# A change to a kernel

A Trainium2 kernel in raw Bass for eight cores. Each change is traced through the code before it is run; then its result is given, and at the end why.

## The inputs

From the reference program:

~~~python
D_MODEL = 1024
BATCH = 8
SEQ = 2048
DEPTH = 1
DEC_BATCH = 128
DEC_SEQ = 8
PAST_LEN = 16384
MIX_WIDTH = D_MODEL
SGU_WIDTH = MIX_WIDTH // 2
SGU_GROUPS = 8
SGU_GROUP_DIM = SGU_WIDTH // SGU_GROUPS
SGU_CHUNK = 128
RET_WIDTH = MIX_WIDTH - SGU_WIDTH
RET_HEADS = 4
RET_DK = RET_WIDTH // RET_HEADS
RET_DV = RET_WIDTH // RET_HEADS
RET_CHUNK = 128
ROPE_THETA = 10000.0
PLE_DIM = 256
RMS_EPS = 1e-6
LN_EPS = 1e-5
IN_WIDTH = 3 * SGU_WIDTH + RET_HEADS * (2 * RET_DK + 2 * RET_DV)
def setup_inputs(seed: int = 0) -> dict:
    key = jax.random.key(seed)
    ks = jax.random.split(key, 16)
    f32 = jnp.float32
    nrm = lambda k, shape, s: jax.random.normal(k, shape, f32) * s
    return {
        "x_prompt": nrm(ks[0], (BATCH, SEQ, D_MODEL), 1.0),
        "x_sample": nrm(ks[1], (DEC_BATCH, DEC_SEQ, D_MODEL), 1.0),
        "state_ret": nrm(ks[2], (DEPTH, DEC_BATCH, RET_HEADS, RET_DK, RET_DV), 0.5),
        "p_prompt": nrm(ks[3], (DEPTH, BATCH, SEQ, PLE_DIM), 1.0),
        "p_sample": nrm(ks[4], (DEPTH, DEC_BATCH, DEC_SEQ, PLE_DIM), 1.0),
        "w_in": nrm(ks[5], (DEPTH, D_MODEL, IN_WIDTH), D_MODEL ** -0.5),
        "w_out": nrm(ks[6], (DEPTH, MIX_WIDTH, D_MODEL), MIX_WIDTH ** -0.5),
        "norm_pre": 1.0 + nrm(ks[7], (DEPTH, D_MODEL), 0.05),
        "norm_post": 1.0 + nrm(ks[8], (DEPTH, D_MODEL), 0.05),
        "sgu_w": nrm(ks[9], (DEPTH, SGU_GROUPS, SGU_CHUNK, SGU_CHUNK), SGU_CHUNK ** -0.5),
        "sgu_b": 1.0 + nrm(ks[10], (DEPTH, SGU_GROUPS, SGU_CHUNK), 0.1),
        "sgu_ln": 1.0 + nrm(ks[11], (DEPTH, SGU_WIDTH), 0.05),
        "ret_gn": 1.0 + nrm(ks[12], (DEPTH, RET_HEADS * RET_DV), 0.05),
        "w_ple_proj": nrm(ks[13], (DEPTH, PLE_DIM, D_MODEL), PLE_DIM ** -0.5),
        "w_ple_gate": nrm(ks[14], (DEPTH, D_MODEL, D_MODEL), D_MODEL ** -0.5),
    }
~~~

## The kernel

This version passes the check below. Parts that the changes do not touch are left out, as marked.

~~~python
import numpy as np
from contextlib import ExitStack
import concourse.bass as bass
import concourse.mybir as mybir
from concourse.bass_utils import run_bass_kernel_spmd
F32 = mybir.dt.float32
BF16 = mybir.dt.bfloat16
ALU = mybir.AluOpType
AF = mybir.ActivationFunctionType
NCORES = 8
D = 1024
SEQ = 2048
NCH = 16
INW = 3584
PLE = 256
PAST = 16384
RMS_EPS = 1e-6
LN_EPS = 1e-5
GAM = [1.0 - 2.0 ** (-5.0 - h) for h in range(4)]
NSLOT = 4
SPOS = 7
NPOS = NCH + 1
TILE = list(range(NCH))
TILE.insert(SPOS, NCH)
SU, SV, SG, ZQ, ZK, ZV, RG = 0, 1, 2, 3, 4, 5, 6
Z_ORDER = ([(p, ZQ) for p in range(4)] + [(p, ZK) for p in range(4)] + [(p, SV) for p in range(4)]
# ... lines 27 to 29 left out
Z_AT = {b: i for i, b in enumerate(Z_ORDER)}
Z_DONE = {SU: "z_su", SV: "z_sv", SG: "z_sg", ZQ: "z_q", ZK: "z_k", ZV: "z_v", RG: "z_rg"}
Z_FREE = {SU: "su", SV: "sv", SG: "sg", ZQ: "rotq", ZK: "rotk", ZV: "vb", RG: "g2"}
W_BLOCKS = [ZQ, ZK, SV, SU, ZV, RG, SG]
CF = {}
# ... lines 35 to 39 left out
CF_W = _off
def _host_consts():
    cf = np.zeros((128, CF_W), np.float32)
    def put(name, arr):
        o, w = CF[name]
        cf[:, o:o + w] = np.asarray(arr, np.float64).reshape(128, w).astype(np.float32)
# ... lines 46 to 64 left out
    def rope(pos):
        ang = pos.astype(np.float64)[:, None] * inv[None, :]
        c, s = np.cos(ang), np.sin(ang)
        return np.concatenate([c, c, -s, s], axis=1).astype(np.float32)
    rope_all = np.concatenate([rope(np.arange(SEQ)).reshape(NCH, 128, 256), rope(PAST + t8)[None]], axis=0)
    return cf, np.ascontiguousarray(rope_all)
NSTG = 7
STG_NAMES = ([("w", nb, c) for nb in W_BLOCKS[:5] for c in range(4)] + ["wsT"]
             + [("w", nb, c) for nb in W_BLOCKS[5:] for c in range(4)])
PLAIN_NAMES = [("wout", k) for k in range(8)] + [("wgate", k) for k in range(8)] + [("wple", k) for k in range(2)] + ["wsTs"]
SLOT_OF = {n: i % NSTG for i, n in enumerate(STG_NAMES)}
SLOT_OF.update({n: (len(STG_NAMES) + 2 + i) % 5 for i, n in enumerate(PLAIN_NAMES)})
SLOT_LIST = [[n for n in STG_NAMES + PLAIN_NAMES if SLOT_OF[n] == i] for i in range(NSTG)]
SLOT_USE = {n: j + 1 for names in SLOT_LIST for j, n in enumerate(names)}
W_AT = {(nb, c): 4 * i + c + 1 for i, nb in enumerate(W_BLOCKS) for c in range(4)}
PLAIN_AT = {n: 29 + (i // 2) for i, n in enumerate(PLAIN_NAMES[:18])}
XT_USE0 = len(SLOT_LIST[4]) - 3
def prompt_tiles(pos):
    return pos + 1 if pos < SPOS else pos
def build_program():
    nc = bass.Bass("TRN2", target_bir_lowering=False, dynamic_dma_scratch_size=1024)
    def din(name, shape):
        return nc.dram_tensor(name, list(shape), F32, kind="ExternalInput").ap()
    def dout(name, shape):
        return nc.dram_tensor(name, list(shape), F32, kind="ExternalOutput").ap()
# ... lines 90 to 92 left out
    st_in = din("st", [16, 4, 128, 128])
# ... lines 94 to 110 left out
    st = ExitStack()
    with st:
        def sb(name, shape, dt=F32):
            return st.enter_context(nc.sbuf_tensor("s_" + name, list(shape), dt))
        def psum(name, shape, dt=F32):
            return st.enter_context(nc.psum_tensor("ps_" + name, list(shape), dt))
# ... lines 117 to 124 left out
        dd = sb("dd", [128, 4, 128])
# ... lines 126 to 133 left out
        mhalf = sb("mhalf", [128, 4])
        X = [sb("x%d" % i, [128, D]) for i in range(NSLOT)]
        A = [sb("xt%d" % i, [128, 8, 128], BF16) for i in range(NSLOT)]
        QK = [sb("qk%d" % i, [128, 8, 128], BF16) for i in range(NSLOT)]
        VX = [sb("vx%d" % i, [128, 512], BF16) for i in range(NSLOT)]
        KRB = [sb("kr%d" % i, [128, 512], BF16) for i in range(NSLOT)]
        SUB = [sb("su%d" % i, [128, 512]) for i in range(NSLOT)]
        PT = [sb("pt%d" % i, [128, 2, 128], BF16) for i in range(NSLOT)]
        RP = [sb("rope%d" % i, [128, 256]) for i in range(NSLOT)]
        QR = [sb("qr%d" % i, [128, 512], BF16) for i in range(NSLOT)]
        VB = [sb("vb%d" % i, [128, 512], BF16) for i in range(2)]
        VH = [sb("vh%d" % i, [128, 512], BF16) for i in range(2)]
        SC = [sb("sc%d" % i, [128, 4, 128], BF16) for i in range(2)]
        TMP = [sb("tmp%d" % i, [128, 512]) for i in range(6)]
        BA = [sb("ba%d" % i, [128, 1024]) for i in range(2)]
# ... lines 149 to 151 left out
        ZZ = psum("z", [128, 1024])
        TT = psum("t", [128, 512])
        GG = psum("g", [128, 2560])
        PTv = TT[:].bitcast(BF16).rearrange("p (k n) -> p k n", k=8)
        def sems(eng, names):
            return {n: st.enter_context(nc.semaphore(eng + "_" + n)) for n in names.split()}
        pe_s = sems("pe", "xt z_su z_sv z_sg z_q z_k z_v z_rg qkt qt7 sc u o sgu mxt out x1t gate ple si so su7 tout tple tx1 tgate")
        act_s = sems("act", "sq xta wa vb sv su sg g2 qk qk7 sbf mx dump x1 th s0a so tsq tx1a tth")
        dve_s = sems("dve", "ident xtd wd rotq rotk st6 mv svn vx sc S gst gmv ot mixa d x1 x1b th y vm km s1 sgb wsT wsTs td tx1 tx1b tg ty")
        pool_s = sems("pool", "mhalf ms rstd rms e2 dd qr kr vh ve rs sgm mixb gve grs ms2 rstd2 pt xt s0p vx7 tms")
        d_stg = [st.enter_context(nc.semaphore("d_stg%d" % i)) for i in range(NSTG)]
        d_x = [st.enter_context(nc.semaphore("d_x%d" % i)) for i in range(NSLOT)]
        d_rp = [st.enter_context(nc.semaphore("d_rp%d" % i)) for i in range(NSLOT)]
        d_y = [st.enter_context(nc.semaphore("d_y%d" % i)) for i in range(NSLOT)]
        d_st = [st.enter_context(nc.semaphore("d_st%d" % i)) for i in range(5)]
        d_ss = [st.enter_context(nc.semaphore("d_ss%d" % i)) for i in range(5)]
        d_c = sems("dma", "ld_ident ld_cf ld_gT ld_gln ld_gn ld_bT ld_gpost ld_p st_v st_sp st_yt0 st_yt1")
        def cfs(name):
            o, w = CF[name]
            return cf[:, o:o + w]
        def h4(ap):
            return ap.rearrange("p (h n) -> p h n", h=4)
        def flat(ap):
            return ap.rearrange("p k n -> p (k n)")
        stg = [stage[:, i * 1024:(i + 1) * 1024] for i in range(4)] + [xst[:], BA[0][:], BA[1][:]]
        stb = stage[:].bitcast(BF16)
        S0f = [stage[:, i * 512:(i + 1) * 512] for i in range(3)] + [SUB[2][:], SUB[3][:]]
        S0b = [stb[:, 3072 + i * 512:3584 + i * 512] for i in range(4)]
        KRS = stb[:, 5120:5632]
        VM = stb[:, 5632:7680].rearrange("p (b h n) -> p b h n", b=4, h=4)
        KM = [QR[2][:], QR[3][:], stb[:, 7680:8192], KRS]
        def sl(pos):
            return pos % NSLOT
        def zb(pos, nb):
            i = Z_AT[pos, nb] % 2
            return ZZ[:, i * 512:(i + 1) * 512]
        def gb(i):
            return GG[:, i * 512:(i + 1) * 512]
        def kr_of(pos):
            return KRS if pos == SPOS else KRB[sl(pos)][:]
        def su_of(pos):
            return SUB[pos if pos < 4 else pos % 2][:]
        def qr_of(pos):
            return QR[pos if pos < 4 else pos % 2][:]
        def tq(pos):
            i = (2 * pos) % 6 if pos < 4 else 0
            return TMP[i], TMP[i + 1]
        def tk(pos):
            i = (2 * pos + 2) % 6 if pos < 4 else 2
            return TMP[i], TMP[i + 1]
        def tsv(pos):
            return TMP[(4, 5, 0, 1)[pos] if pos < 4 else 3 if pos == SPOS else 0]
        def tot(pos):
            return TMP[(2, 4, 0, 2)[pos] if pos < 4 else 5]
        def tg2(pos):
            return TMP[(3, 5, 1, 3)[pos] if pos < 4 else 4]
        def tsg(pos):
            return TMP[(4, 5, 0, 1)[pos] if pos < 4 else 2]
        def bd(pos):
            return BA[pos % 2 if pos < 4 else 0]
        def bth(pos):
            return BA[pos % 2 if pos < 4 else 1]
        def sc_(pos, a, b):
            return stat[sl(pos)][:, a:b]
        def ssq(pos):
            return sc_(pos, 0, 1)
        def ms(pos):
            return sc_(pos, 1, 2)
        def rstd(pos):
            return sc_(pos, 2, 3)
        def rms(pos):
            return sc_(pos, 3, 4)
        def e2(pos):
            return sc_(pos, 4, 8)
        def gve(pos):
            return sc_(pos, 8, 12)
        def grs(pos):
            return sc_(pos, 12, 16)
        def ssq2(pos):
            return sc_(pos, 16, 17)
        def ms2(pos):
            return sc_(pos, 17, 18)
        def rstd2(pos):
            return sc_(pos, 18, 19)
        def mv(pos):
            return sc_(pos, 25, 27)
        def ve(pos):
            return sc_(pos, 27, 28)
        def rs(pos):
            return sc_(pos, 28, 29)
        def x_count(pos):
            return 16 * (pos // NSLOT + 1)
        OB = {0: 4, 1: 0, 2: 1, 3: 4}
        def ob(pos):
            return OB[pos] if pos < 4 else 4
        def og(pos):
            return 2 * (pos % 2) if pos < 4 else 0
        def pg(pos):
            return (0, 2, 0, 2)[pos] if pos < 4 else 2
        def sp_program(e):
# ... lines 252 to 264 left out
            def w_chunk(nb, c):
                i = SLOT_OF["w", nb, c]
                src = w_in.rearrange("(k p) n -> p k n", p=128)[:, 2 * c:2 * c + 2, nb * 512:(nb + 1) * 512]
                free_slot(("w", nb, c))
                e.dma_start(out=stg[i].rearrange("p (k n) -> p k n", k=2), in_=src).then_inc(d_stg[i], 16)
            def plain(name, src, p=128, cols=1024):
                i = SLOT_OF[name]
                free_slot(name)
                e.dma_start(out=stg[i][0:p, 0:cols], in_=src).then_inc(d_stg[i], 16)
            def x_load(pos):
                if pos >= NSLOT:
                    e.wait_ge(d_y[sl(pos)], x_count(pos - NSLOT))
                e.dma_start(out=X[sl(pos)][:], in_=x_d[TILE[pos]]).then_inc(d_x[sl(pos)], 16)
            def rope_load(pos):
                if pos >= NSLOT:
                    e.wait_ge(dve_s["rotk"], pos - NSLOT + 1)
                e.dma_start(out=RP[sl(pos)][:], in_=rope_d[TILE[pos]]).then_inc(d_rp[sl(pos)], 16)
            def xT_load(pos):
                if pos == 4:
                    e.wait_ge(dve_s["wsTs"], 1)
                else:
                    e.wait_ge(pool_s["xt"], pos - 4)
                e.dma_start(out=xst[:], in_=xT_d[TILE[pos]]).then_inc(d_stg[4], 16)
            def p_load(pos):
                if pos > 0:
                    e.wait_ge(pool_s["pt"], pos)
                e.dma_start(out=pst[:], in_=pT_d[TILE[pos]]).then_inc(d_c["ld_p"], 16)
            def y_store(pos):
                e.wait_ge(dve_s["y"], pos + 1)
                dst = ys if pos == SPOS else yp[TILE[pos] * 128:(TILE[pos] + 1) * 128, :]
                e.dma_start(out=dst, in_=X[sl(pos)][:]).then_inc(d_y[sl(pos)], 16)
            def state_load(f):
                i = f % 5
                if f == 0:
                    e.wait_ge(wd, 37)
                    e.wait_ge(wa, 37)
                if f == 3:
                    e.wait_ge(dve_s["mixa"], 4)
                if 5 <= f < 21:
                    b = f - 5
                    e.wait_ge(act_s["s0a"] if b % 2 == 0 else pool_s["s0p"], b // 2 + 1)
                if f >= 21:
                    e.wait_ge(d_ss[i], 16 * len([b for b in range(f - 20) if (16 + b) % 5 == i]))
                if f < 16:
                    src = st_in[f].rearrange("h d e -> d h e")
                else:
                    gi, h = (f - 16) // 4, f % 4
                    src = st_in[4 * gi:4 * gi + 4, h].rearrange("b d e -> d b e")
                e.dma_start(out=h4(S0f[i]), in_=src).then_inc(d_st[i], 16)
            def state_store(b):
                i = (16 + b) % 5
                e.wait_ge(dve_s["s1"], b + 1)
                gi, h = b // 4, b % 4
                e.dma_start(out=ss_out[4 * gi:4 * gi + 4, h].rearrange("b d e -> d b e"), in_=h4(S0f[i])).then_inc(d_ss[i], 16)
            e.dma_start(out=cf[:, 0:128], in_=cf_d[:, 0:128]).then_inc(d_c["ld_ident"], 16)
            x_load(0)
# ... lines 321 to 374 left out
            for pos in range(5, NPOS):
# ... lines 376 to 384 left out
                    rope_load(pos + 3)
                if pos + 1 < NPOS:
                    p_load(pos + 1)
                if pos == SPOS - 1:
                    for f in range(5):
                        state_load(f)
                if pos == SPOS:
                    for f in range(5, 9):
                        state_load(f)
                if pos > SPOS:
                    for b in range(3 * (pos - SPOS - 1), min(16, 3 * (pos - SPOS - 1) + 1)):
                        state_store(b)
                if pos > 5:
                    y_store(u - 1)
                if pos == SPOS:
                    for f in range(9, 20):
                        state_load(f)
                if pos > SPOS:
                    b0 = 3 * (pos - SPOS - 1)
# ... lines 404 to 423 left out
        def pe_program(e):
# ... lines 425 to 469 left out
            def q7tr():
                e.wait_ge(act_s["x1"], SPOS - 1)
                e.wait_ge(pool_s["qr"], SPOS + 1)
                for h in range(4):
                    m = e.transpose(out=PTv[:, h, :], in_=qr_of(SPOS)[:, h * 128:(h + 1) * 128], identity=identb[:])
                m.then_inc(pe_s["qt7"], 1)
            def k7tr():
                e.wait_ge(pool_s["kr"], SPOS + 1)
                for h in range(4):
                    m = e.transpose(out=PTv[:, 4 + h, :], in_=KRS[:, h * 128:(h + 1) * 128], identity=identb[:])
                m.then_inc(pe_s["qkt"], 1)
            def scores(pos):
                e.wait_ge(act_s["qk"], pos + 1)
                g = h4(gb(2))
                for h in range(4):
                    m = e.matmul(out=g[:, h, :], lhsT=QK[sl(pos)][:, 4 + h, :], rhs=QK[sl(pos)][:, h, :], start=True, stop=True)
                m.then_inc(pe_s["sc"], 1)
            def uu(pos):
                e.wait_ge(pool_s["vh"], pos + 1)
                g = h4(gb(3))
                kr = KRB[sl(pos)]
                for h in range(4):
                    m = e.matmul(out=g[:, h, :], lhsT=kr[:, h * 128:(h + 1) * 128], rhs=VH[pos % 2][:, h * 128:(h + 1) * 128], start=True, stop=True)
                m.then_inc(pe_s["u"], 1)
            def oo(pos):
                t = TILE[pos]
                e.wait_ge(dve_s["sc"], pos + 1)
                if t > 0:
                    e.wait_ge(act_s["sbf"], t)
                o4 = h4(gb(ob(pos)))
                for h in range(4):
                    m = e.matmul(out=o4[:, h, :], lhsT=SC[pos % 2][:, h, :], rhs=VB[pos % 2][:, h * 128:(h + 1) * 128], start=True, stop=(t == 0))
                    if t > 0:
                        m = e.matmul(out=o4[:, h, :], lhsT=QK[sl(pos)][:, h, :], rhs=Sbf[t % 2][:, h, :], start=False, stop=True)
                m.then_inc(pe_s["o"], 1)
# ... lines 505 to 515 left out
            def mixtr(pos):
                e.wait_ge(dve_s["mixa"], pos + 1)
                e.wait_ge(pool_s["mixb"], pos + 1)
                for h in range(4):
                    e.transpose(out=PTv[:, h, :], in_=VX[sl(pos)][:, h * 128:(h + 1) * 128], identity=identb[:])
                for h in range(4):
                    m = e.transpose(out=PTv[:, 4 + h, :], in_=KRB[sl(pos)][:, h * 128:(h + 1) * 128], identity=identb[:])
                m.then_inc(pe_s["mxt"], 1)
            def out_half(pos, n):
                if n == 0:
                    e.wait_ge(act_s["mx"], pos + 1)
                for k in range(8):
                    if pos == 0 and n == 0:
                        e.wait_ge(wd if k % 2 == 0 else wa, PLAIN_AT["wout", k])
                    m = e.matmul(out=gb(og(pos) + n), lhsT=A[sl(pos)][:, k, :], rhs=wout[:, k, n * 512:(n + 1) * 512], start=(k == 0), stop=(k == 7))
                m.then_inc(pe_s["out"], 1)
            def x1tr(pos):
                e.wait_ge(dve_s["x1b"], pos + 1)
                for k in range(8):
                    m = e.transpose(out=PTv[:, k, :], in_=QK[sl(pos)][:, k, :], identity=identb[:])
                m.then_inc(pe_s["x1t"], 1)
            def gate(pos):
                e.wait_ge(act_s["x1"], pos + 1)
                for n in range(2):
                    for k in range(8):
                        if pos == 0 and n == 0:
                            e.wait_ge(wd if k % 2 == 0 else wa, PLAIN_AT["wgate", k])
                        m = e.matmul(out=gb(og(pos) + n), lhsT=A[sl(pos)][:, k, :], rhs=wgate[:, k, n * 512:(n + 1) * 512], start=(k == 0), stop=(k == 7))
                m.then_inc(pe_s["gate"], 1)
            def ple(pos):
                e.wait_ge(pool_s["pt"], pos + 1)
                for n in range(2):
                    for k in range(2):
                        if pos == 0 and n == 0:
                            e.wait_ge(wd if k == 0 else wa, 37)
                        m = e.matmul(out=gb(pg(pos) + n), lhsT=PT[sl(pos)][:, k, :], rhs=wple[:, k, n * 512:(n + 1) * 512], start=(k == 0), stop=(k == 1))
                m.then_inc(pe_s["ple"], 1)
            def s_inter(b):
                if b == 0:
                    e.wait_ge(dve_s["ot"], SPOS)
                    e.wait_ge(act_s["qk7"], 1)
                e.wait_ge(act_s["s0a"] if b % 2 == 0 else pool_s["s0p"], b // 2 + 1)
                o4 = h4(gb(4))
                for h in range(4):
                    r = e.matmul(out=o4[:, h, 8 * b:8 * b + 8], lhsT=S0b[b % 4][:, h * 128:(h + 1) * 128], rhs=QK[sl(SPOS)][:, h, 8 * b:8 * b + 8],
                                 start=(b == 0 and h == 0), stop=False)
                r.then_inc(pe_s["si"], 1)
            def s_out():
                e.wait_ge(dve_s["sc"], SPOS + 1)
                o4 = h4(gb(4))
                for h in range(4):
                    m = e.matmul(out=o4[:, h, :], lhsT=VB[SPOS % 2][:, h * 128:(h + 1) * 128], rhs=SC[SPOS % 2][:, h, :], start=False, stop=(h == 3))
                m.then_inc(pe_s["so"], 1)
            def s_otr():
                o4 = h4(gb(4))
                e.wait_ge(act_s["so"], 1)
                for h in range(4):
                    m = e.transpose(out=o4[:, h, :], in_=tot(SPOS)[:, h * 128:(h + 1) * 128], identity=cfs("ident"))
                m.then_inc(pe_s["o"], 1)
            def s_upd(b):
                gi, h = b // 4, b % 4
                if b == 0:
                    e.wait_ge(dve_s["vm"], 1)
                if b % 4 == 0:
                    e.wait_ge(dve_s["km"], b // 4 + 1)
                if b > 0:
                    e.wait_ge(dve_s["s1"], b)
                e.matmul(out=h4(gb(4)), lhsT=KM[gi][:, h * 128:(h + 1) * 128], rhs=VM[:, :, h, :], start=True, stop=True).then_inc(pe_s["su7"], 1)
            xtr(0)
            z(0, ZQ)
# ... lines 586 to 706 left out
            def fill(pos, n, m=0):
                if pos == SPOS:
                    for _ in range(min(n, len(inter))):
                        s_inter(inter.pop(0))
                elif pos > SPOS and m and upd:
                    if upd[0] % 3 == 0:
                        e.wait_ge(dve_s["ot"], pos)
                    s_upd(upd.pop(0))
# ... lines 715 to 817 left out
        def act_program(e):
            wa = act_s["wa"]
            def w_cast(nb, c):
                i, k = SLOT_OF["w", nb, c], 2 * c + 1
                if nb == ZQ and c == 0:
                    e.wait_ge(d_c["ld_gT"], 16)
                e.wait_ge(d_stg[i], 16 * SLOT_USE["w", nb, c])
                e.activation(out=win[:, k, nb * 512:(nb + 1) * 512], in_=stg[i][:, 512:1024], func=AF.Identity, scale=gT[:, k:k + 1]).then_inc(wa, 1)
            def plain(name, dst, scale):
                i = SLOT_OF[name]
                e.wait_ge(d_stg[i], 16 * SLOT_USE[name])
                if name[0] == "wout" and name[1] >= 4:
                    if name[1] == 5:
                        e.wait_ge(d_c["ld_gn"], 16)
                    e.activation(out=dst, in_=stg[i], func=AF.Identity, scale=gn[:, name[1] - 4:name[1] - 3]).then_inc(wa, 1)
                else:
                    e.activation(out=dst, in_=stg[i], func=AF.Copy, scale=scale).then_inc(wa, 1)
            def sq(pos):
                e.wait_ge(d_x[sl(pos)], x_count(pos))
                e.activation(out=flat(QK[sl(pos)][:]), in_=X[sl(pos)][:], func=AF.Square, accum_out=ssq(pos)).then_inc(act_s["sq"], 1)
            def xta(pos):
                g0 = 2 * (pos % 2)
                gx = GG[:, g0 * 512:(g0 + 2) * 512].rearrange("p (k n) -> p k n", k=8)
                e.wait_ge(pe_s["xt"], 2 * pos + 2)
                e.activation(out=A[sl(pos)][:, 4:8, :], in_=gx[:, 4:8, :], func=AF.Copy).then_inc(act_s["xta"], 1)
            def vb(pos):
                e.wait_ge(pool_s["rms"], pos + 1)
                e.wait_ge(pe_s["z_v"], pos + 1)
                e.activation(out=VB[pos % 2][:], in_=zb(pos, ZV), func=AF.Identity, scale=rms(pos)).then_inc(act_s["vb"], 1)
            def sv(pos):
                if pos == 0:
                    e.wait_ge(pool_s["rstd"], 4)
                if pos < 4:
                    e.wait_ge(pool_s["kr"], 2 if pos < 2 else 3)
                else:
                    e.wait_ge(pool_s["kr"] if pos == SPOS else pool_s["qr"], pos + 1)
                e.wait_ge(pe_s["z_sv"], pos + 1)
                e.activation(out=tsv(pos)[:], in_=zb(pos, SV), func=AF.Gelu_apprx_tanh, scale=rstd(pos)).then_inc(act_s["sv"], 1)
            def su(pos):
                e.wait_ge(pe_s["z_su"], pos + 1)
                e.activation(out=su_of(pos), in_=zb(pos, SU), func=AF.Gelu_apprx_tanh, scale=rstd(pos)).then_inc(act_s["su"], 1)
            def sg(pos):
                if pos < 4:
                    e.wait_ge(pool_s["mixb"], (2, 2, 3, 3)[pos])
                else:
                    e.wait_ge(pool_s["kr"], pos + 1)
                e.wait_ge(pe_s["z_sg"], pos + 1)
                e.activation(out=tsg(pos)[:], in_=zb(pos, SG), func=AF.Silu, scale=rstd(pos)).then_inc(act_s["sg"], 1)
            def g2(pos):
                if pos == 3:
                    e.wait_ge(pool_s["mixb"], 1)
                if pos == 4:
                    e.wait_ge(pool_s["sgm"], 4)
                if pos > 4:
                    e.wait_ge(pool_s["mixb"], pos)
                e.wait_ge(pe_s["z_rg"], pos + 1)
                e.activation(out=tg2(pos)[:], in_=zb(pos, RG), func=AF.Silu, scale=rstd(pos)).then_inc(act_s["g2"], 1)
            def qk(pos):
                e.wait_ge(pe_s["qkt"], pos + 1)
                if pos == SPOS:
                    e.activation(out=QK[sl(pos)][:, 4:8, :], in_=PTv[:, 4:8, :], func=AF.Copy).then_inc(act_s["qk"], 1)
                else:
                    e.activation(out=QK[sl(pos)][:], in_=PTv, func=AF.Copy).then_inc(act_s["qk"], 1)
            def q7():
                e.wait_ge(pe_s["qt7"], 1)
                e.activation(out=QK[sl(SPOS)][:, 0:4, :], in_=PTv[:, 0:4, :], func=AF.Copy).then_inc(act_s["qk7"], 1)
            def sbf(pos):
                t = TILE[pos]
                e.wait_ge(dve_s["S"], prompt_tiles(pos))
                e.activation(out=Sbf[(t + 1) % 2][:], in_=Sst[:], func=AF.Copy).then_inc(act_s["sbf"], 1)
            def mx(pos):
                e.wait_ge(pe_s["mxt"], pos + 1)
                e.activation(out=A[sl(pos)][:], in_=PTv, func=AF.Copy).then_inc(act_s["mx"], 1)
            def dump(pos):
                e.wait_ge(pe_s["out"], 2 * pos + 2)
                e.activation(out=flat(A[sl(pos)][:]), in_=GG[:, og(pos) * 512:(og(pos) + 2) * 512], func=AF.Square, accum_out=ssq2(pos)).then_inc(act_s["dump"], 1)
            def x1(pos):
                e.wait_ge(pe_s["x1t"], pos + 1)
                e.activation(out=A[sl(pos)][:], in_=PTv, func=AF.Copy).then_inc(act_s["x1"], 1)
            def th(pos):
                if pos < 4:
                    e.wait_ge(dve_s["x1"], pos + 3) if pos < 2 else e.wait_ge(dve_s["y"], pos - 1)
                else:
                    e.wait_ge(dve_s["y"], pos)
                e.wait_ge(pe_s["gate"], pos + 1)
                e.activation(out=bth(pos)[:], in_=GG[:, og(pos) * 512:(og(pos) + 2) * 512], func=AF.Tanh, scale=0.5).then_inc(act_s["th"], 1)
            def s0(b):
                f = b
                e.wait_ge(d_st[f % 5], 16 * (f // 5 + 1))
                if b >= 4:
                    e.wait_ge(pe_s["si"], b - 3)
                e.activation(out=S0b[b % 4], in_=S0f[f % 5], func=AF.Copy).then_inc(act_s["s0a"], 1)
            def so():
                e.wait_ge(pe_s["so"], 1)
                e.wait_ge(pool_s["mixb"], SPOS)
                e.activation(out=tot(SPOS)[:], in_=gb(4), func=AF.Copy).then_inc(act_s["so"], 1)
            sq(0)
            xta(0)
# ... lines 916 to 999 left out
            sg(4)
            sq(5)
            sbf(4)
            inter = list(range(0, 16, 2))
            for pos in range(5, NPOS):
                u = pos - 1
                if pos > 5:
                    th(u - 1)
                if pos == SPOS:
                    q7()
                    s0(inter.pop(0))
                mx(u)
                if pos == SPOS:
                    s0(inter.pop(0))
                vb(pos)
                if pos == SPOS:
                    s0(inter.pop(0))
                    s0(inter.pop(0))
                qk(pos)
                dump(u)
                if pos == SPOS:
                    s0(inter.pop(0))
                    s0(inter.pop(0))
                sv(pos)
                if pos == SPOS:
                    s0(inter.pop(0))
                su(pos)
                if pos == SPOS:
                    s0(inter.pop(0))
                g2(pos)
                if pos == SPOS:
                    so()
# ... lines 1032 to 1041 left out
            for n in range(2):
                e.wait_ge(pe_s["tout"], n + 1)
                e.activation(out=flat(QK[s][:, 4 * n:4 * n + 4, :]), in_=ZZ[:, n * 512:(n + 1) * 512], func=AF.Square,
                             accum_out=ssq2(last) if n == 0 else sc_(last, 62, 63)).then_inc(act_s["tsq"], 1)
            for n in range(2):
                e.wait_ge(pe_s["tx1"], n + 1)
                e.activation(out=A[s][:, 4 * n:4 * n + 4, :], in_=PTv[:, 4 * n:4 * n + 4, :], func=AF.Copy).then_inc(act_s["tx1a"], 1)
            e.wait_ge(dve_s["y"], last)
            for m in range(2):
                e.wait_ge(pe_s["tgate"], 2 + m + 1)
                e.activation(out=BA[1][:, m * 512:(m + 1) * 512], in_=gb(2 + m), func=AF.Tanh, scale=0.5).then_inc(act_s["tth"], 1)
        def dve_program(e):
            wd = dve_s["wd"]
            def w_cast(nb, c):
                i, k = SLOT_OF["w", nb, c], 2 * c
                if nb == ZQ and c == 0:
                    e.wait_ge(d_c["ld_gT"], 16)
                e.wait_ge(d_stg[i], 16 * SLOT_USE["w", nb, c])
                e.tensor_scalar(out=win[:, k, nb * 512:(nb + 1) * 512], in0=stg[i][:, 0:512], scalar1=gT[:, k:k + 1], scalar2=None, op0=ALU.mult).then_inc(wd, 1)
# ... lines 1061 to 1071 left out
            def xtd(pos):
                g0 = 2 * (pos % 2)
                gx = GG[:, g0 * 512:(g0 + 2) * 512].rearrange("p (k n) -> p k n", k=8)
                e.wait_ge(pe_s["xt"], 2 * pos + 1)
                e.tensor_copy(out=A[sl(pos)][:, 0:4, :], in_=gx[:, 0:4, :]).then_inc(dve_s["xtd"], 1)
# ... lines 1077 to 1105 left out
            def st6(pos):
                e.wait_ge(act_s["sv"], pos + 1)
                e.bn_stats(out=sc_(pos, 19, 25), in_=tsv(pos)[:]).then_inc(dve_s["st6"], 1)
            def mv_(pos):
                e.wait_ge(dve_s["st6"], pos + 1)
                e.bn_aggr(out=mv(pos), in_=sc_(pos, 19, 25)).then_inc(dve_s["mv"], 1)
            def svn(pos):
                t = tsv(pos)[:]
                e.wait_ge(pool_s["rs"], pos + 1)
                e.tensor_scalar(out=t, in0=t, scalar1=mv(pos)[:, 0:1], scalar2=rs(pos), op0=ALU.subtract, op1=ALU.mult).then_inc(dve_s["svn"], 1)
            def vx(pos):
                t = tsv(pos)[:]
                if pos == 0:
                    e.wait_ge(d_c["ld_gln"], 16)
                if pos == SPOS:
                    e.wait_ge(dve_s["svn"], pos + 1)
                    e.tensor_tensor(out=t, in0=t, in1=gln[:], op=ALU.mult).then_inc(dve_s["svn"], 1)
                else:
                    e.wait_ge(dve_s["svn"], pos + 1 if pos < SPOS else pos + 2)
                    e.tensor_tensor(out=VX[sl(pos)][:], in0=t, in1=gln[:], op=ALU.mult).then_inc(dve_s["vx"], 1)
# ... lines 1126 to 1151 left out
            def gst(pos, h):
                if h == 0:
                    e.wait_ge(pe_s["o"], pos + 1)
                m = e.bn_stats(out=sc_(pos, 29 + 6 * h, 35 + 6 * h), in_=h4(gb(ob(pos)))[:, h, :])
                if h == 3:
                    m.then_inc(dve_s["gst"], 1)
            def gmv(pos):
                e.wait_ge(dve_s["gst"], pos + 1)
                for h in range(4):
                    m = e.bn_aggr(out=sc_(pos, 53 + 2 * h, 55 + 2 * h), in_=sc_(pos, 29 + 6 * h, 35 + 6 * h))
                m.then_inc(dve_s["gmv"], 1)
# ... lines 1163 to 1175 left out
            def sgb(pos):
                if pos == 0:
                    e.wait_ge(d_c["ld_bT"], 16)
                c = 8 if pos == SPOS else 0
                e.wait_ge(pe_s["sgu"], pos + 1)
                g8 = gb(2).rearrange("p (g n) -> p g n", g=8)
                e.tensor_tensor(out=g8, in0=g8, in1=bT[:, c:c + 8].unsqueeze(2).to_broadcast([128, 8, 64]), op=ALU.add).then_inc(dve_s["sgb"], 1)
            def mixa(pos):
                e.wait_ge(pool_s["sgm"], pos + 1)
                e.wait_ge(dve_s["sgb"], pos + 1)
                e.tensor_tensor(out=VX[sl(pos)][:], in0=su_of(pos), in1=gb(2), op=ALU.mult).then_inc(dve_s["mixa"], 1)
            def dmul(pos):
                g = GG[:, og(pos) * 512:(og(pos) + 2) * 512]
                if pos == 0:
                    e.wait_ge(d_c["ld_gpost"], 16)
                    e.wait_ge(act_s["wa"], 28)
                if 2 <= pos < 4:
                    e.wait_ge(dve_s["x1"], pos - 1)
                if pos >= 4:
                    e.wait_ge(dve_s["y"], 3) if pos == 4 else e.wait_ge(dve_s["x1"], pos)
                e.wait_ge(pool_s["rstd2"], pos + 1)
                e.scalar_tensor_tensor(out=bd(pos)[:], in0=g, scalar=rstd2(pos), in1=gpost[:], op0=ALU.mult, op1=ALU.mult).then_inc(dve_s["d"], 1)
            def x1(pos):
                e.wait_ge(dve_s["d"], pos + 1)
                e.tensor_tensor(out=X[sl(pos)][:], in0=X[sl(pos)][:], in1=bd(pos)[:], op=ALU.add).then_inc(dve_s["x1"], 1)
            def x1b(pos):
                e.wait_ge(dve_s["x1"], pos + 1)
                e.tensor_copy(out=flat(QK[sl(pos)][:]), in_=X[sl(pos)][:]).then_inc(dve_s["x1b"], 1)
            def thm(pos):
                e.wait_ge(act_s["th"], pos + 1)
                e.wait_ge(pe_s["ple"], pos + 1)
                e.scalar_tensor_tensor(out=bth(pos)[:], in0=bth(pos)[:], scalar=1.0, in1=GG[:, pg(pos) * 512:(pg(pos) + 2) * 512], op0=ALU.add, op1=ALU.mult).then_inc(dve_s["th"], 1)
            def yadd(pos):
                e.wait_ge(dve_s["th"], pos + 1)
                e.tensor_tensor(out=X[sl(pos)][:], in0=X[sl(pos)][:], in1=bth(pos)[:], op=ALU.add).then_inc(dve_s["y"], 1)
            def s1(b):
                i = (16 + b) % 5
                e.wait_ge(d_st[i], 16 * ((16 + b) // 5 + 1))
                e.wait_ge(pe_s["su7"], b + 1)
                e.scalar_tensor_tensor(out=S0f[i], in0=S0f[i], scalar=float(GAM[b % 4] ** 8), in1=gb(4), op0=ALU.mult, op1=ALU.add).then_inc(dve_s["s1"], 1)
            def km(gi):
                e.tensor_scalar(out=KM[gi], in0=KRS, scalar1=cfs("gm4")[:, gi:gi + 1], scalar2=None, op0=ALU.mult).then_inc(dve_s["km"], 1)
            e.wait_ge(d_c["ld_ident"], 16)
            e.tensor_copy(out=identb[:], in_=cfs("ident")).then_inc(dve_s["ident"], 1)
# ... lines 1220 to 1349 left out
            for pos in range(5, NPOS):
# ... lines 1351 to 1360 left out
                if pos > 5:
                    yadd(u - 1)
                if pos == SPOS:
                    e.wait_ge(wd, 37)
                    e.wait_ge(act_s["wa"], 37)
                    e.wait_ge(pool_s["vh"], SPOS + 1)
                    for bb in range(4):
                        m = e.tensor_scalar(out=VM[:, bb], in0=h4(VH[SPOS % 2][:]), scalar1=cfs("bm4")[:, bb:bb + 1], scalar2=None, op0=ALU.mult)
                    m.then_inc(dve_s["vm"], 1)
                    e.wait_ge(pool_s["kr"], SPOS + 1)
                    for gi in range(3):
                        km(gi)
# ... lines 1373 to 1417 left out
        def pool_program(e):
            def chain(pos):
                e.wait_ge(act_s["sq"], pos + 1)
                e.tensor_scalar(out=ms(pos), in0=ssq(pos), scalar1=1.0 / D, scalar2=RMS_EPS, op0=ALU.mult, op1=ALU.add).then_inc(pool_s["ms"], 1)
                e.wait_ge(pool_s["ms"], pos + 1)
                e.tensor_tensor(out=rstd(pos), in0=ms(pos), in1=mhalf[:, 0:1], op=ALU.pow).then_inc(pool_s["rstd"], 1)
                if pos >= 4:
                    gn_eps(pos)
                e.wait_ge(pool_s["rstd"], pos + 1)
                e.tensor_tensor(out=rms(pos), in0=rstd(pos), in1=rstd(pos), op=ALU.mult).then_inc(pool_s["rms"], 1)
            def gn_eps(pos):
                if pos == 0:
                    e.wait_ge(d_c["ld_cf"], 16)
                e.tensor_scalar(out=e2(pos), in0=cfs("gepss" if pos == SPOS else "geps"), scalar1=ms(pos), scalar2=None, op0=ALU.mult).then_inc(pool_s["e2"], 1)
            def xt(pos):
                e.wait_ge(d_stg[4], 16 * (XT_USE0 + pos))
                e.wait_ge(pe_s["gate"], pos - 3)
                e.tensor_copy(out=flat(A[sl(pos)][:]), in_=xst[:]).then_inc(pool_s["xt"], 1)
            def pt(pos):
                e.wait_ge(d_c["ld_p"], 16 * (pos + 1))
                if pos >= 4:
                    e.wait_ge(pe_s["ple"], pos - 3)
                e.tensor_copy(out=flat(PT[sl(pos)][:]), in_=pst[:]).then_inc(pool_s["pt"], 1)
            def qr(pos):
                ra, rb = tq(pos)
                e.wait_ge(dve_s["rotq"], pos + 1)
                e.tensor_tensor(out=qr_of(pos), in0=ra[:], in1=rb[:], op=ALU.add).then_inc(pool_s["qr"], 1)
            def kr(pos):
                ra, rb = tk(pos)
                if pos == SPOS:
                    e.wait_ge(dve_s["wd"], 37)
                    e.wait_ge(act_s["wa"], 37)
                e.wait_ge(dve_s["rotk"], pos + 1)
                e.tensor_tensor(out=kr_of(pos), in0=ra[:], in1=rb[:], op=ALU.add).then_inc(pool_s["kr"], 1)
            def vh(pos):
                wk = cfs("wkvs" if pos == SPOS else "wkv")
                e.wait_ge(act_s["vb"], pos + 1)
                e.tensor_tensor(out=h4(VH[pos % 2][:]), in0=h4(VB[pos % 2][:]), in1=wk.unsqueeze(2).to_broadcast([128, 4, 128]), op=ALU.mult).then_inc(pool_s["vh"], 1)
            def lnr(pos):
                e.wait_ge(dve_s["mv"], pos + 1)
                e.tensor_scalar(out=ve(pos), in0=mv(pos)[:, 1:2], scalar1=LN_EPS, scalar2=None, op0=ALU.add).then_inc(pool_s["ve"], 1)
                e.wait_ge(pool_s["ve"], pos + 1)
                e.tensor_tensor(out=rs(pos), in0=ve(pos), in1=mhalf[:, 0:1], op=ALU.pow).then_inc(pool_s["rs"], 1)
            def sgm(pos):
                e.wait_ge(act_s["sg"], pos + 1)
                e.tensor_tensor(out=su_of(pos), in0=su_of(pos), in1=tsg(pos)[:], op=ALU.mult).then_inc(pool_s["sgm"], 1)
            def mixb(pos):
                e.wait_ge(act_s["g2"], pos + 1)
                e.wait_ge(dve_s["ot"], pos + 1)
                e.tensor_tensor(out=KRB[sl(pos)][:], in0=tot(pos)[:], in1=tg2(pos)[:], op=ALU.mult).then_inc(pool_s["mixb"], 1)
            def gnr(pos):
                gm = sc_(pos, 53, 61).rearrange("p (h a) -> p h a", h=4)
                e.wait_ge(pool_s["e2"], pos + 1)
                e.wait_ge(dve_s["gmv"], pos + 1)
                e.tensor_tensor(out=gve(pos), in0=gm[:, :, 1], in1=e2(pos), op=ALU.add).then_inc(pool_s["gve"], 1)
                e.wait_ge(pool_s["gve"], pos + 1)
                e.tensor_tensor(out=grs(pos), in0=gve(pos), in1=mhalf[:], op=ALU.pow).then_inc(pool_s["grs"], 1)
            def r2(pos):
                e.wait_ge(act_s["dump"], pos + 1)
                e.tensor_scalar(out=ms2(pos), in0=ssq2(pos), scalar1=1.0 / D, scalar2=RMS_EPS, op0=ALU.mult, op1=ALU.add).then_inc(pool_s["ms2"], 1)
                e.wait_ge(pool_s["ms2"], pos + 1)
                e.tensor_tensor(out=rstd2(pos), in0=ms2(pos), in1=mhalf[:, 0:1], op=ALU.pow).then_inc(pool_s["rstd2"], 1)
            def s0(b):
                e.wait_ge(d_st[b % 5], 16 * (b // 5 + 1))
                if b >= 4:
                    e.wait_ge(pe_s["si"], b - 3)
                e.tensor_copy(out=S0b[b % 4], in_=S0f[b % 5]).then_inc(pool_s["s0p"], 1)
            e.memset(mhalf[:], -0.5).then_inc(pool_s["mhalf"], 1)
            e.wait_ge(pool_s["mhalf"], 1)
            chain(0)
            chain(1)
# ... lines 1489 to 1492 left out
            for h in range(4):
                m = e.tensor_scalar(out=dd[:, h, :], in0=cfs("tm"), scalar1=cfs("dcol")[:, h:h + 1], scalar2=None, op0=ALU.mult)
            m.then_inc(pool_s["dd"], 1)
            qr(1)
            qr(2)
# ... lines 1498 to 1541 left out
            chain(5)
            gnr(4)
            pt(5)
            for pos in range(5, NPOS):
                u = pos - 1
                mixb(u)
                qr(pos)
                if pos == SPOS:
                    s0(1)
                kr(pos)
                if pos == SPOS:
                    s0(3)
                vh(pos)
                if pos == SPOS:
                    s0(5)
                    s0(7)
                if pos + 2 < NPOS:
                    xt(pos + 2)
                if pos + 1 < NPOS:
                    pt(pos + 1)
                r2(u)
                if pos == SPOS:
                    s0(9)
                    s0(11)
                    s0(13)
                lnr(pos)
                if pos != SPOS:
                    gnr(pos)
                if pos == SPOS:
                    s0(15)
                    e.wait_ge(dve_s["svn"], SPOS + 2)
                    e.tensor_copy(out=VX[sl(SPOS)][:], in_=tsv(SPOS)[:]).then_inc(pool_s["vx7"], 1)
                sgm(pos)
                if pos == SPOS:
                    gnr(pos)
                if pos + 1 < NPOS:
                    chain(pos + 1)
            last = NCH
            mixb(last)
            e.wait_ge(act_s["tsq"], 1)
            e.tensor_scalar(out=sc_(last, 61, 62), in0=ssq2(last), scalar1=1.0 / D, scalar2=RMS_EPS, op0=ALU.mult, op1=ALU.add).then_inc(pool_s["tms"], 1)
            e.wait_ge(act_s["tsq"], 2)
            e.wait_ge(pool_s["tms"], 1)
            e.tensor_scalar(out=ms2(last), in0=sc_(last, 62, 63), scalar1=1.0 / D, scalar2=sc_(last, 61, 62), op0=ALU.mult, op1=ALU.add).then_inc(pool_s["ms2"], 1)
            e.wait_ge(pool_s["ms2"], last + 1)
            e.tensor_tensor(out=rstd2(last), in0=ms2(last), in1=mhalf[:, 0:1], op=ALU.pow).then_inc(pool_s["rstd2"], 1)
        with nc.Block() as block:
            block.sync(sp_program)
# ... lines 1590 to 1594 left out
_PROG = {}
def _get_program():
    if "nc" not in _PROG:
        _PROG["nc"] = build_program()
    return _PROG["nc"]
def _prep(x_prompt, x_sample, state_ret, p_prompt, p_sample, w_in, w_out, norm_pre, norm_post,
# ... lines 1601 to 1615 left out
    bT = np.ascontiguousarray(np.concatenate([sgu_b.T, np.tile(sgu_b[:, :8], (1, 16)).T], axis=1))
# ... lines 1617 to 1643 left out
~~~

## The check

Each version is built for the chip and then run in the instruction-level simulator with its race detector on. The run must end, and the outputs must be finite and agree with the reference within bounds. A version can fail by a data race, a semaphore race, a deadlock, NaN or inf, wrong values, a read of memory that it has not written, or a refusal by the build. The simulator fills memory that was never written with NaN and refuses most reads of bytes that still belong to an earlier tile.

## Change 1, to the kernel above

~~~diff
--- before.py
+++ after.py
@@ -82,7 +82,7 @@
 def prompt_tiles(pos):
     return pos + 1 if pos < SPOS else pos
 def build_program():
-    nc = bass.Bass("TRN2", target_bir_lowering=False, dynamic_dma_scratch_size=1024)
+    nc = bass.Bass("TRN2", target_bir_lowering=False, dynamic_dma_scratch_size=4096)
     def din(name, shape):
         return nc.dram_tensor(name, list(shape), F32, kind="ExternalInput").ap()
     def dout(name, shape):
@@ -156,14 +156,15 @@
         def sems(eng, names):
             return {n: st.enter_context(nc.semaphore(eng + "_" + n)) for n in names.split()}
         pe_s = sems("pe", "xt z_su z_sv z_sg z_q z_k z_v z_rg qkt qt7 sc u o sgu mxt out x1t gate ple si so su7 tout tple tx1 tgate")
-        act_s = sems("act", "sq xta wa vb sv su sg g2 qk qk7 sbf mx dump x1 th s0a so tsq tx1a tth")
+        act_s = sems("act", "sq xta wa vb sv su sg g2 qk qk7 sbf mx dump x1 th so tsq tx1a tth")
         dve_s = sems("dve", "ident xtd wd rotq rotk st6 mv svn vx sc S gst gmv ot mixa d x1 x1b th y vm km s1 sgb wsT wsTs td tx1 tx1b tg ty")
-        pool_s = sems("pool", "mhalf ms rstd rms e2 dd qr kr vh ve rs sgm mixb gve grs ms2 rstd2 pt xt s0p vx7 tms")
+        pool_s = sems("pool", "mhalf ms rstd rms e2 dd qr kr vh ve rs sgm mixb gve grs ms2 rstd2 pt xt vx7 tms")
         d_stg = [st.enter_context(nc.semaphore("d_stg%d" % i)) for i in range(NSTG)]
         d_x = [st.enter_context(nc.semaphore("d_x%d" % i)) for i in range(NSLOT)]
         d_rp = [st.enter_context(nc.semaphore("d_rp%d" % i)) for i in range(NSLOT)]
         d_y = [st.enter_context(nc.semaphore("d_y%d" % i)) for i in range(NSLOT)]
         d_st = [st.enter_context(nc.semaphore("d_st%d" % i)) for i in range(5)]
+        d_sb = [st.enter_context(nc.semaphore("d_sb%d" % i)) for i in range(4)]
         d_ss = [st.enter_context(nc.semaphore("d_ss%d" % i)) for i in range(5)]
         d_c = sems("dma", "ld_ident ld_cf ld_gT ld_gln ld_gn ld_bT ld_gpost ld_p st_v st_sp st_yt0 st_yt1")
         def cfs(name):
@@ -176,7 +177,9 @@
         stg = [stage[:, i * 1024:(i + 1) * 1024] for i in range(4)] + [xst[:], BA[0][:], BA[1][:]]
         stb = stage[:].bitcast(BF16)
         S0f = [stage[:, i * 512:(i + 1) * 512] for i in range(3)] + [SUB[2][:], SUB[3][:]]
-        S0b = [stb[:, 3072 + i * 512:3584 + i * 512] for i in range(4)]
+        S0B_AT = [11, 12, 13, 14, 15, 2, 3, 4, 5, None, 0, 1, 6, 7, 8, 9]
+        S0b = [SUB[2][:].bitcast(BF16)[:, 0:512] if j is None else stb[:, j * 512:(j + 1) * 512] for j in S0B_AT]
+        S0F_SI = {16: 7, 17: 9, 18: 10, 20: 12}
         KRS = stb[:, 5120:5632]
         VM = stb[:, 5632:7680].rearrange("p (b h n) -> p b h n", b=4, h=4)
         KM = [QR[2][:], QR[3][:], stb[:, 7680:8192], KRS]
@@ -295,21 +298,14 @@
                 e.dma_start(out=dst, in_=X[sl(pos)][:]).then_inc(d_y[sl(pos)], 16)
             def state_load(f):
                 i = f % 5
-                if f == 0:
-                    e.wait_ge(wd, 37)
-                    e.wait_ge(wa, 37)
-                if f == 3:
+                if f in S0F_SI:
+                    e.wait_ge(pe_s["si"], S0F_SI[f])
+                if f == 19:
                     e.wait_ge(dve_s["mixa"], 4)
-                if 5 <= f < 21:
-                    b = f - 5
-                    e.wait_ge(act_s["s0a"] if b % 2 == 0 else pool_s["s0p"], b // 2 + 1)
                 if f >= 21:
                     e.wait_ge(d_ss[i], 16 * len([b for b in range(f - 20) if (16 + b) % 5 == i]))
-                if f < 16:
-                    src = st_in[f].rearrange("h d e -> d h e")
-                else:
-                    gi, h = (f - 16) // 4, f % 4
-                    src = st_in[4 * gi:4 * gi + 4, h].rearrange("b d e -> d b e")
+                gi, h = (f - 16) // 4, f % 4
+                src = st_in[4 * gi:4 * gi + 4, h].rearrange("b d e -> d b e")
                 e.dma_start(out=h4(S0f[i]), in_=src).then_inc(d_st[i], 16)
             def state_store(b):
                 i = (16 + b) % 5
@@ -385,19 +381,13 @@
                     rope_load(pos + 3)
                 if pos + 1 < NPOS:
                     p_load(pos + 1)
-                if pos == SPOS - 1:
-                    for f in range(5):
-                        state_load(f)
-                if pos == SPOS:
-                    for f in range(5, 9):
-                        state_load(f)
                 if pos > SPOS:
                     for b in range(3 * (pos - SPOS - 1), min(16, 3 * (pos - SPOS - 1) + 1)):
                         state_store(b)
                 if pos > 5:
                     y_store(u - 1)
                 if pos == SPOS:
-                    for f in range(9, 20):
+                    for f in range(16, 20):
                         state_load(f)
                 if pos > SPOS:
                     b0 = 3 * (pos - SPOS - 1)
@@ -554,10 +544,10 @@
                 if b == 0:
                     e.wait_ge(dve_s["ot"], SPOS)
                     e.wait_ge(act_s["qk7"], 1)
-                e.wait_ge(act_s["s0a"] if b % 2 == 0 else pool_s["s0p"], b // 2 + 1)
+                e.wait_ge(d_sb[b // 4], 64)
                 o4 = h4(gb(4))
                 for h in range(4):
-                    r = e.matmul(out=o4[:, h, 8 * b:8 * b + 8], lhsT=S0b[b % 4][:, h * 128:(h + 1) * 128], rhs=QK[sl(SPOS)][:, h, 8 * b:8 * b + 8],
+                    r = e.matmul(out=o4[:, h, 8 * b:8 * b + 8], lhsT=S0b[b][:, h * 128:(h + 1) * 128], rhs=QK[sl(SPOS)][:, h, 8 * b:8 * b + 8],
                                  start=(b == 0 and h == 0), stop=False)
                 r.then_inc(pe_s["si"], 1)
             def s_out():
@@ -901,12 +891,6 @@
                     e.wait_ge(dve_s["y"], pos)
                 e.wait_ge(pe_s["gate"], pos + 1)
                 e.activation(out=bth(pos)[:], in_=GG[:, og(pos) * 512:(og(pos) + 2) * 512], func=AF.Tanh, scale=0.5).then_inc(act_s["th"], 1)
-            def s0(b):
-                f = b
-                e.wait_ge(d_st[f % 5], 16 * (f // 5 + 1))
-                if b >= 4:
-                    e.wait_ge(pe_s["si"], b - 3)
-                e.activation(out=S0b[b % 4], in_=S0f[f % 5], func=AF.Copy).then_inc(act_s["s0a"], 1)
             def so():
                 e.wait_ge(pe_s["so"], 1)
                 e.wait_ge(pool_s["mixb"], SPOS)
@@ -1000,32 +984,18 @@
             sg(4)
             sq(5)
             sbf(4)
-            inter = list(range(0, 16, 2))
             for pos in range(5, NPOS):
                 u = pos - 1
                 if pos > 5:
                     th(u - 1)
                 if pos == SPOS:
                     q7()
-                    s0(inter.pop(0))
                 mx(u)
-                if pos == SPOS:
-                    s0(inter.pop(0))
                 vb(pos)
-                if pos == SPOS:
-                    s0(inter.pop(0))
-                    s0(inter.pop(0))
                 qk(pos)
                 dump(u)
-                if pos == SPOS:
-                    s0(inter.pop(0))
-                    s0(inter.pop(0))
                 sv(pos)
-                if pos == SPOS:
-                    s0(inter.pop(0))
                 su(pos)
-                if pos == SPOS:
-                    s0(inter.pop(0))
                 g2(pos)
                 if pos == SPOS:
                     so()
@@ -1210,7 +1180,7 @@
                 e.tensor_tensor(out=X[sl(pos)][:], in0=X[sl(pos)][:], in1=bth(pos)[:], op=ALU.add).then_inc(dve_s["y"], 1)
             def s1(b):
                 i = (16 + b) % 5
-                e.wait_ge(d_st[i], 16 * ((16 + b) // 5 + 1))
+                e.wait_ge(d_st[i], 16 * ((16 + b) // 5 - (2 if i else 3)))
                 e.wait_ge(pe_s["su7"], b + 1)
                 e.scalar_tensor_tensor(out=S0f[i], in0=S0f[i], scalar=float(GAM[b % 4] ** 8), in1=gb(4), op0=ALU.mult, op1=ALU.add).then_inc(dve_s["s1"], 1)
             def km(gi):
@@ -1361,8 +1331,7 @@
                 if pos > 5:
                     yadd(u - 1)
                 if pos == SPOS:
-                    e.wait_ge(wd, 37)
-                    e.wait_ge(act_s["wa"], 37)
+                    e.wait_ge(pe_s["si"], 5)
                     e.wait_ge(pool_s["vh"], SPOS + 1)
                     for bb in range(4):
                         m = e.tensor_scalar(out=VM[:, bb], in0=h4(VH[SPOS % 2][:]), scalar1=cfs("bm4")[:, bb:bb + 1], scalar2=None, op0=ALU.mult)
@@ -1478,10 +1447,12 @@
                 e.wait_ge(pool_s["ms2"], pos + 1)
                 e.tensor_tensor(out=rstd2(pos), in0=ms2(pos), in1=mhalf[:, 0:1], op=ALU.pow).then_inc(pool_s["rstd2"], 1)
             def s0(b):
-                e.wait_ge(d_st[b % 5], 16 * (b // 5 + 1))
-                if b >= 4:
-                    e.wait_ge(pe_s["si"], b - 3)
-                e.tensor_copy(out=S0b[b % 4], in_=S0f[b % 5]).then_inc(pool_s["s0p"], 1)
+                if b == 0:
+                    e.wait_ge(dve_s["wd"], 37)
+                    e.wait_ge(act_s["wa"], 37)
+                if b == 9:
+                    e.wait_ge(dve_s["mixa"], 3)
+                e.dma_start(out=h4(S0b[b]), in_=st_in[b].rearrange("h d e -> d h e")).then_inc(d_sb[b // 4], 16)
             e.memset(mhalf[:], -0.5).then_inc(pool_s["mhalf"], 1)
             e.wait_ge(pool_s["mhalf"], 1)
             chain(0)
@@ -1542,6 +1513,11 @@
             chain(5)
             gnr(4)
             pt(5)
+            states = list(range(16))
+            def s0s(pos, n):
+                if pos in (SPOS - 2, SPOS - 1):
+                    for _ in range(n):
+                        s0(states.pop(0))
             for pos in range(5, NPOS):
                 u = pos - 1
                 mixb(u)
~~~

### Trace

1. The diff in order.
   - `dynamic_dma_scratch_size` goes from 1024 to 4096.
   - Semaphores `act_s["s0a"]` and `pool_s["s0p"]` are removed, and `d_sb[0..3]` is added.
   - `S0b` becomes 16 entries placed by `S0B_AT`: 15 are 512-column bf16 blocks of `stb`, and b=9 sits in `SUB[2]`. `S0F_SI` is added.
   - `state_load`: the branches for f<16 are dropped and the waits become `S0F_SI`, `mixa` and `d_ss`.
   - sp loop: the loads of f 0..8 are removed, and f 9..19 becomes 16..19.
   - `s_inter`: waits on `d_sb[b // 4]` at 64 and reads `S0b[b]`.
   - act: `s0` and its calls are removed.
   - dve `s1`: new `d_st` thresholds. Before the VM write, `si` >= 5 replaces `wd`/`wa` 37.
   - pool `s0(b)`: becomes a DMA from `st_in[b]` into `S0b[b]`, incrementing `d_sb[b // 4]` by 16.
   - pool: `states` and a helper `s0s(pos, n)` are added before the loop. No later hunk follows.

2. Scratch. The per-partition growth is 3072 bytes if the parameter counts that way. The allocations of `stage`, `win`, `cf` and others are among the left-out lines, so no total can be formed and no refusal can be derived.

3. Legality of the new DMA. `e.dma_start(out=h4(S0b[b]), in_=st_in[b]...)` runs in `pool_program`, from an fp32 source to a bf16 destination. The Trainium skill's DMA page ties casting during a DMA to the GpSimd queue, which is the queue used. The destination is 128 partitions from dim 0, with h and e as later dims inside the row. It is legal.

4. `S0f` side. `S0F_SI = {16: 7, 17: 9, 18: 10, 20: 12}`.
   - f=16: i=1, fp32 columns 512..1023, bf16 blocks 2 and 3, which hold b=5 and b=6; `si` 7 covers both.
   - f=17: i=2, blocks 4 and 5, b=7 and 8; `si` 9 covers them.
   - f=18: `SUB[2]`, b=9; `si` 10 covers it.
   - f=20: i=0, blocks 0 and 1, b=10 and 11; `si` 12 covers them.
   - f=19: `SUB[3]`, guarded by `mixa` 4.
   The overlays are guarded.

5. `s1` thresholds, `16 * ((16 + b) // 5 - (2 if i else 3))`. b=0: i=1, 3-2=1, so 16. b=4: i=0, 4-3=1, so 16. b=5: i=1, 4-2=2, so 32. b=15: 31, i=1, 6-2=4, so 64; the loads on slot 1 are f=16, 21, 26, 31, four of them. The counts match.

6. VM overlay. VM is `stb[5632:7680]`, blocks 11 to 14, holding b=0..3; `KM[2]` is block 15, b=4. `e.wait_ge(pe_s["si"], 5)` precedes both writes in the DVE loop, so the five reads come first. KRS is block 10, which `S0B_AT` does not contain, so `kr(SPOS)` does not touch a state.

7. Who calls `s0` now? The new waits inside it are `if b == 0:` on `wd` and `wa` 37, and `if b == 9:` on `mixa` 3. The helper is:
   `def s0s(pos, n):` / `if pos in (SPOS - 2, SPOS - 1):` / `s0(states.pop(0))`.
   It runs only where `s0s` is called. The last hunk ends with the context lines `for pos in range(5, NPOS):`, `u = pos - 1` and `mixb(u)`. Its header, `-1542,6 +1513,11`, adds exactly the five helper lines. The loop body is printed in the kernel in full and holds no call to `s0s`. `states` is therefore never popped.

8. The loop body does still hold its old calls, under `if pos == SPOS:`: `s0(1)`, `s0(3)`, `s0(5)`, `s0(7)`, `s0(9)`, `s0(11)`, `s0(13)`, `s0(15)`. They call the redefined `s0`, so each issues one DMA. Totals at the end of Pool's stream:
   - `d_sb[0]`: b=1 and 3, 32.
   - `d_sb[1]`: b=5 and 7, 32.
   - `d_sb[2]`: b=9 and 11, 32.
   - `d_sb[3]`: b=13 and 15, 32.
   The even b were formerly cast by the ACT `s0`, whose calls are all removed, as are the sp loads for f<16. No printed line fills `S0b[0]` or any other even entry, and no other line increments `d_sb`. The name is new in this diff, so the left-out lines of the unchanged kernel cannot use it.

9. The consumer. At SPOS `fill` calls `s_inter(inter.pop(0))`. For b=0: `e.wait_ge(dve_s["ot"], SPOS)`, `e.wait_ge(act_s["qk7"], 1)`, then `e.wait_ge(d_sb[b // 4], 64)`. The semaphore tops out at 32, so this wait is never met. The PE queue stops there and `si` stays at 0. On DVE, `e.wait_ge(pe_s["si"], 5)` then blocks at SPOS, and on sp, `state_load(16)` blocks at `si` >= 7. On ACT, `so()` waits for `pe_s["so"]`, which follows the stopped matmuls. Later tiles cannot finish.

10. Could a race be met before the stop? `s0(1)` writes block 12, inside `stg[3]`, and the `wd`/`wa` 37 wait is skipped because b=0 is never issued. Is the write ordered after the weight casts? `ple(0)` on PE waits for both counters at 37, and Pool has earlier run `pt(pos)` with `e.wait_ge(pe_s["ple"], pos - 3)`, for instance `pt(5)` at 2. That chain puts all 37 casts on each engine before the DMA. `wsTs` is the remaining plain load: its slot is (29 + 2 + 18) % 5 = 4, which is `xst`, not `stage`.

11. Other early writes. `s0(9)` writes `SUB[2]`, last used by tile 2, and carries its wait on `mixa` 3; `su_of` for pos >= 4 uses `SUB[0]` and `SUB[1]`. VM, `KM[2]` and the `S0f` loads that could overlap the odd states never start, because they wait on `si`. No race precedes the stop on the printed lines.

12. Never-written reads. `S0b[0]` is unwritten, but the matmul that would read it stands behind the wait on 64, so it is not executed and no NaN is read.

13. Weighing. The certain event on every schedule is the unmet wait on `d_sb[0]` at 64 with only 32 available. The only competitor is a space refusal from the larger scratch, which cannot be formed from the printed lines. The forecast is a hang.

Verdict before the run: it deadlocks (chance of passing: 2 in 100).

### Result

The version deadlocked.

~~~text
DeadlockException: Deadlock detected!
simulate(): machine quiescent with 5 timeline(s) still parked — deadlock:
  Core 0: PE is stuck at I-1679 (EventSemaphore, just before kernel.py:550): d_sb0 (Sem221) is 32 and must be >= 64. Everything found on this core that adds to it has run; PL I-5583 (DMACopy, kernel.py:1455) is the last in program order.
  Core 0: PL is stuck at I-5584 (EventSemaphore, just before kernel.py:1424): act_vb (Sem129) is 7 and must be >= 8. ACT I-3860 (Activation, kernel.py:836) would add 1, but comes 4 instructions after I-3856, where ACT is stuck; 9 more instructions would add to it.
  Core 0: ACT is stuck at I-3856 (EventSemaphore, just before kernel.py:880): pe_mxt (Sem114) is 6 and must be >= 7. PE I-1700 (Matmult, kernel.py:512) would add 1, but comes 21 instructions after I-1679, where PE is stuck; 10 more instructions would add to it.
  Core 0: DVE is stuck at I-4652 (EventSemaphore, just before kernel.py:1337): pe_si (Sem119) is 0 and must be >= 5. PE I-1683 (Matmult, kernel.py:550) would add 1, but comes 4 instructions after I-1679, where PE is stuck; 15 more instructions would add to it.
  Core 0: SP is stuck at I-239 (EventSemaphore, just before kernel.py:309): pe_si (Sem119) is 0 and must be >= 7. PE I-1683 (Matmult, kernel.py:550) would add 1, but comes 4 instructions after I-1679, where PE is stuck; 15 more instructions would add to it.
~~~

## Trying a fix

Steps 7 to 9 found it: `s0s` is never called, and the old odd `s0` calls give `d_sb0` its 32 of 64. A repair must issue all sixteen states once, in list order, so that `s0(0)` and `s0(9)` guard the destinations; hence calls in Pool's loop.

~~~diff
--- before.py
+++ after.py
@@ -1523,13 +1523,9 @@
                 mixb(u)
                 qr(pos)
-                if pos == SPOS:
-                    s0(1)
+                s0s(pos, 2)
                 kr(pos)
-                if pos == SPOS:
-                    s0(3)
+                s0s(pos, 2)
                 vh(pos)
-                if pos == SPOS:
-                    s0(5)
-                    s0(7)
+                s0s(pos, 2)
                 if pos + 2 < NPOS:
                     xt(pos + 2)
@@ -1537,13 +1533,9 @@
                     pt(pos + 1)
                 r2(u)
-                if pos == SPOS:
-                    s0(9)
-                    s0(11)
-                    s0(13)
+                s0s(pos, 2)
                 lnr(pos)
                 if pos != SPOS:
                     gnr(pos)
                 if pos == SPOS:
-                    s0(15)
                     e.wait_ge(dve_s["svn"], SPOS + 2)
                     e.tensor_copy(out=VX[sl(SPOS)][:], in_=tsv(SPOS)[:]).then_inc(pool_s["vx7"], 1)
~~~

Eight states go out at position 5 and eight at 6, so each `d_sb` reaches 64, and the 37 and `mixa` waits precede the writes they guard. Removing the old calls prevents second writes. The risks are the descriptor scratch, now 4096, with more copies in flight, and the order in left-out DVE and PE lines around `si` 5, where a hidden deadlock could show. Both look likely to hold. Chance of passing: 87 in 100.

The patched version passed the check.

The pass confirms that sixteen loads, eight in each of two positions, bring every `d_sb` to 64, and that neither the larger scratch nor the order around `si` 5 stops the run; the patched version was not run on a chip. The patch cures the fault, because all sixteen states are loaded. It adds no wait to the code, though the waits in `s0(0)` now run, and it gives up no part of the change. The try asks for more than is needed with "in list order": `s0(9)` carries its own wait wherever it is called, and only `s0(0)` has to come first for its waits to cover the loads after it.

## Why change 1 failed

The deciding rule is the code's own count: a group's wait for 64 needs four loads of 16, and two were left. Before the change these lines were protected by one load and one cast per state: SP loaded f = 0..15, ACT's `s0` cast the even states and Pool's the odd ones. A chip would hang too (not run): the Trainium skill's page "Debugging Trainium Hangs" names unsatisfiable semaphore waits as a cause.

The trace in hindsight. The forecast of a hang was right, and by the real cause; steps 7 to 9 decided it.

Step 8 is loose in "Totals at the end of Pool's stream": Pool parks in `vh(7)`, so the loads from `s0(5)` on are never issued, and `s0(1)` and `s0(3)` alone make the total on `d_sb[0]`. Step 9 puts ACT's wait at `so()`; the message has ACT stopped earlier, in `mx(6)`. Step 12 calls `S0b[0]` unwritten: no state was loaded there, but block 11 lies inside `stg[2]`, where weights were staged, so a read of it would have met old weight bytes and not the NaN fill.

Step 2's scratch doubt is settled: the failing version was built and simulated, and the patched version passed. Step 10's order on Pool is printed, since `pt(5)` stands before the loop; only the order of PE's `ple` calls is in left-out lines. No race was reported before the stop, and none in the patched version.

To carry over. When a change redefines a helper and adds a new driver for it, look for the driver's call sites and for old calls left in place, then count the increments per semaphore against the wait.
